# A change to a kernel

A Trainium2 kernel in Tile for eight cores. Each change is traced through the code before it is run; then its result is given, and at the end why.

## The inputs

From the reference program:

~~~python
D_MODEL = 1024
BATCH = 1
SEQ = 1024
DEPTH = 1
CHUNK = 64
Q_BLOCK = 128
POOL_WIDTH = D_MODEL // 2
POOL_WINDOWS = (2, 4, 8, 16)
N_POOL_GROUPS = len(POOL_WINDOWS)
POOL_GROUP = POOL_WIDTH // N_POOL_GROUPS
SB_HEAD_DIM = 64
SB_HEADS = (D_MODEL // 2) // SB_HEAD_DIM
SB_WIDTH = SB_HEADS * SB_HEAD_DIM
IN_WIDTH = POOL_WIDTH + 3 * SB_WIDTH
N_BRANCHES = 2
D_FF = 4 * D_MODEL
RMS_EPS = 1e-6
kernel_name = "hybrid_pool_stickbreak_block"
_drawn_inputs = setup_float32
def setup_float32(seed: int = 0) -> dict:
    key = jax.random.key(0)
    ks = jax.random.split(key, 20)
    f32 = jnp.float32
    nrm = lambda k, shape, fan_in: jax.random.normal(k, shape, f32) * (fan_in ** -0.5)
    gain = lambda k, n: 1.0 + 0.02 * jax.random.normal(k, (n,), f32)
    return {
        "x": jax.random.normal(ks[0], (BATCH, SEQ, D_MODEL), f32),
        "g_pre_mix": gain(ks[1], D_MODEL),
        "w_in": nrm(ks[2], (D_MODEL, IN_WIDTH), D_MODEL),
        "w_pool_mix": nrm(ks[3], (N_POOL_GROUPS, POOL_GROUP, POOL_GROUP), POOL_GROUP),
        "pool_scale": gain(ks[4], POOL_WIDTH),
        "w_br_pool": nrm(ks[5], (POOL_WIDTH, D_MODEL), POOL_WIDTH),
        "w_br_sb": nrm(ks[6], (SB_WIDTH, D_MODEL), SB_WIDTH),
        "w_gate": nrm(ks[7], (D_MODEL, N_BRANCHES * D_MODEL), D_MODEL),
        "b_gate": 0.01 * jax.random.normal(ks[8], (N_BRANCHES * D_MODEL,), f32),
        "w_out": nrm(ks[9], (D_MODEL, D_MODEL), D_MODEL),
        "g_post_mix": gain(ks[10], D_MODEL),
        "g_pre_mlp": gain(ks[11], D_MODEL),
        "w_up": nrm(ks[12], (D_MODEL, D_FF), D_MODEL),
        "w_down": nrm(ks[13], (D_FF, D_MODEL), D_FF),
        "g_post_mlp": gain(ks[14], D_MODEL),
    }
def setup_float32(seed=0):
    import zlib
    import numpy as np
    out = dict(_drawn_inputs(seed))
    spreads = {}
    factors = {'g_pre_mix': 3.071,
     'pool_scale': 13.29,
     'b_gate': 23.428,
     'g_post_mix': 10.557,
     'g_pre_mlp': 37.414,
     'g_post_mlp': 60.537}
    for name, (base, spread) in spreads.items():
        noise = np.random.default_rng([zlib.crc32(name.encode()), seed]).standard_normal(out[name].shape)
        drawn = base * np.exp(spread * noise) if base else spread * noise
        out[name] = __import__('jax').numpy.asarray(drawn.astype(out[name].dtype))
    for name, factor in factors.items():
        out[name] = (out[name] * factor).astype(out[name].dtype)
    return out
def setup_inputs():
    return {k: jnp.asarray(v).astype(jnp.bfloat16) for k, v in setup_float32(0).items()}
~~~

## The kernel

This version passes the check below.

~~~python
import functools
import ml_dtypes
import numpy as np
from concourse import bass, mybir
from concourse.libnrt import (
    TRN2_NUM_CORES_PER_NODE,
    PhysicalAddress,
    get_dma_mask_from_physical,
    logical_to_physical_core_id,
)
from concourse.kernels.custom_comms.operand import DstId, remote_transfer
BF = mybir.dt.bfloat16
FH = mybir.dt.float16
F32 = mybir.dt.float32
FR = mybir.dt.float32r
ACT = mybir.ActivationFunctionType
ALU = mybir.AluOpType
GROUPS = [list(range(8))]
NODE = TRN2_NUM_CORES_PER_NODE
EPS = 1e-6
WINDOWS = (2, 4, 8, 16)
def input_shard_spec():
    return {
        "w_up": (None, "hbm"),
        "w_down": ("hbm", None),
    }
@functools.cache
def _phys(node_id_4):
    return [logical_to_physical_core_id(lg, node_id_4, trn_type="TRN2") for lg in range(NODE)]
def _peers(arm):
    lg = arm.logical
    base = lg - lg % 8
    return _phys(arm.node_id_4)[base:base + 8], lg % 8
def _pick(mask, n, taken):
    es = [e for e in range(16) if (mask & ~taken) >> e & 1][:n]
    assert len(es) == n
    return sum(1 << e for e in es)
@functools.cache
def _spread(me, peers):
    masks = {p: get_dma_mask_from_physical(me, p) for p in peers}
    cross = 0xFFFF
    for m in masks.values():
        cross &= m
    out, taken = {}, 0
    for p in sorted(peers, key=lambda p: bin(masks[p]).count("1")):
        m = masks[p]
        if bin(m).count("1") == 16:
            m = m & ~cross
        out[p] = _pick(m, 2, taken)
        taken |= out[p]
    return out
@functools.cache
def _pair_plan(node_id_4):
    phys_of = [logical_to_physical_core_id(lg, node_id_4, trn_type="TRN2") for lg in range(NODE)]
    out = {}
    for lg, ps in enumerate(phys_of):
        pd = phys_of[lg ^ 1]
        out[ps] = (pd, get_dma_mask_from_physical(ps, pd))
    return out
def _bands():
    t = np.arange(128)
    d = t[None, :] - t[:, None]
    tab = np.zeros((8, 128, 3, 128), np.float32)
    for c in range(8):
        w = WINDOWS[c // 2]
        eye = (d == 0).astype(np.float32)
        near = ((d >= 0) & (d < w)).astype(np.float32)
        tab[c, :, 0] = near / w - eye
        tab[c, :, 1] = ((d + 128 < w) & (d + 128 >= 0)) / w
        tab[c, :, 2] = near / np.minimum(t + 1, w)[None, :] - eye
    return tab.astype(np.float16)
def kernel(tc, ins, outs):
    nc = tc.nc
    x2 = ins["x"][0]
    out = outs[0][0]
    eye = np.eye(128)
    ki, qi = np.arange(128)[:, None], np.arange(128)[None, :]
    c_id16 = nc.inline_tensor(eye.astype(np.float16), name="c_id16")
    cb = np.stack([eye, np.where(ki < qi, 0.0, -1e30)], 1).astype(ml_dtypes.bfloat16)
    c_b = nc.inline_tensor(np.ascontiguousarray(cb), name="c_b")
    tri = np.stack([-(ki >= qi).astype(np.float32), -np.ones((128, 128), np.float32)], 1)
    c_tri = nc.inline_tensor(np.ascontiguousarray(tri), name="c_tri")
    c_band = nc.inline_tensor(_bands(), name="c_band")
    sp = nc.sync.partition_id()
    POOL = [mybir.EngineType.Pool]
    with (
        tc.sbuf_pool(name="const", bufs=1) as cp,
        tc.sbuf_pool(name="wts", bufs=1) as wp,
        tc.sbuf_pool(name="work", bufs=1) as wk,
        tc.sbuf_pool(name="rg", bufs=1) as rg,
        tc.tile_pool(name="psA", bufs=4, space=bass.MemoryType.PSUM) as psA,
        tc.tile_pool(name="psG", bufs=2, space=bass.MemoryType.PSUM) as psG,
        tc.tile_pool(name="psT", bufs=2, space=bass.MemoryType.PSUM) as psT,
    ):
        class Region:
            def __init__(self, base, size):
                self.base, self.size, self.at, self.tags = base, size, base, {}
            def tile(self, shape, dt, name, tag=None, bufs=1):
                n = int(np.prod(shape[1:])) * (2 if dt in (BF, FH) else 4)
                n = (n + 31) // 32 * 32
                if tag in self.tags:
                    off = self.tags[tag]
                else:
                    off = self.at
                    self.at += n * bufs
                    assert self.at <= self.base + self.size, (name, self.at - self.base, self.size)
                    if tag:
                        self.tags[tag] = off
                kw = dict(tag=tag) if tag else {}
                return rg.tile(list(shape), dt, name=name, offset=off, bufs=bufs, **kw)
            def again(self):
                return Region(self.base, self.size)
        KB = 1024
        early = Region(0, 48 * KB)
        attn = Region(48 * KB, 40 * KB)
        gate = Region(88 * KB, 32 * KB)
        def ps(dt=F32, shape=(128, 512)):
            return psA.tile(list(shape), dt, name="ps", tag="ps")
        def pg_(dt=F32, shape=(128, 512)):
            return psG.tile(list(shape), dt, name="pg", tag="pg")
        def psacc(dt=F32, shape=(128, 512)):
            return psT.tile(list(shape), dt, name="acc", tag="acc")
        cbt = cp.tile([128, 2, 128], BF, name="cbt")
        nc.scalar.dma_start(out=cbt[:], in_=c_b[:, :, :])
        idb, mask = cbt[:, 0, :], cbt[:, 1, :]
        xb = []
        wraw = early.tile([128, 8, 256], BF, name="wraw")
        for r in range(8):
            t = early.tile([128, 1024], BF, name=f"xb{r}")
            nc.sync.dma_start(out=t[:], in_=x2[r * 128:(r + 1) * 128, :])
            xb.append(t)
            if r == 3:
                for i in range(4):
                    off = sp * 64 + (0 if i == 3 else 512 * (i + 1))
                    nc.sync.dma_start(
                        out=wraw[:, :, i * 64:(i + 1) * 64],
                        in_=ins["w_in"][:, bass.ds(off, 64)].rearrange("(k p) c -> p k c", p=128),
                    )
                gpre = cp.tile([128, 8], BF, name="gpre")
                nc.scalar.dma_start(out=gpre[:], in_=ins["g_pre_mix"][:].rearrange("(k p) -> p k", p=128))
        xo = wk.tile([128, 1024], BF, name="xo")
        nc.sync.dma_start(out=xo[:], in_=x2[bass.ds(sp * 128, 128), :])
        id16 = cp.tile([128, 128], FH, name="id16")
        nc.scalar.dma_start(out=id16[:], in_=c_id16[:, :])
        trit = cp.tile([128, 2, 128], FR, name="trit")
        nc.scalar.dma_start(out=trit[:].bitcast(F32), in_=c_tri[:, :, :])
        band = cp.tile([128, 3, 128], FH, name="band")
        nc.sync.dma_start(out=band[:], in_=c_band[bass.ds(sp, 1)].rearrange("o p a b -> p (o a) b"))
        wg = gate.tile([128, 8, 2048], BF, name="wg")
        for i in range(4):
            nc.sync.dma_start(
                out=wg[:, :, i * 512:(i + 1) * 512],
                in_=ins["w_gate"][:, i * 512:(i + 1) * 512].rearrange("(k p) c -> p k c", p=128),
            )
        bg = cp.tile([128, 16], BF, name="bg")
        nc.sync.dma_start(out=bg[:], in_=ins["b_gate"][:].rearrange("(m p) -> p m", p=128))
        wmix = wp.tile([128, 4, 128], BF, name="wmix")
        nc.sync.dma_start(out=wmix[:], in_=ins["w_pool_mix"][:, :, :].rearrange("g p d -> p g d"))
        psc = cp.tile([128, 4], BF, name="psc")
        nc.sync.dma_start(out=psc[:], in_=ins["pool_scale"][:].rearrange("(g p) -> p g", p=128))
        wbp = wp.tile([128, 4, 1024], BF, name="wbp")
        nc.sync.dma_start(out=wbp[:], in_=ins["w_br_pool"][:, :].rearrange("(g p) d -> p g d", p=128))
        wbs = wp.tile([128, 4, 1024], BF, name="wbs")
        nc.sync.dma_start(out=wbs[:], in_=ins["w_br_sb"][:, :].rearrange("(g p) d -> p g d", p=128))
        wo = wp.tile([128, 8, 1024], BF, name="wo")
        nc.sync.dma_start(out=wo[:], in_=ins["w_out"][:, :].rearrange("(k p) d -> p k d", p=128))
        gpm = cp.tile([128, 1024], BF, name="gpm")
        nc.sync.dma_start(out=gpm[:], in_=ins["g_post_mix"][:].partition_broadcast(128))
        gpl = cp.tile([128, 8], BF, name="gpl")
        nc.sync.dma_start(out=gpl[:], in_=ins["g_pre_mlp"][:].rearrange("(k p) -> p k", p=128))
        gpo = cp.tile([128, 1024], BF, name="gpo")
        nc.sync.dma_start(out=gpo[:], in_=ins["g_post_mlp"][:].partition_broadcast(128))
        qT = wk.tile([128, 1024], FH, name="qT")
        kT = wk.tile([128, 1024], FH, name="kT")
        nc.gpsimd.memset(qT[64:128, :], 0.0)
        nc.gpsimd.memset(kT[64:128, :], 0.0)
        nhalf = cp.tile([128, 8], F32, name="nhalf")
        nc.gpsimd.memset(nhalf[:], -0.5)
        ones = cp.tile([128, 128], FH, name="ones")
        nc.gpsimd.memset(ones[:], 1.0)
        epsc = cp.tile([128, 2], F32, name="epsc")
        nc.gpsimd.memset(epsc[:, 0:1], EPS)
        nc.gpsimd.memset(epsc[:, 1:2], float(np.log(0.5)))
        def pool_rsqrt(ss, r, m, scale, w):
            nc.gpsimd.tensor_scalar(out=m, in0=ss, scalar1=scale, scalar2=EPS, op0=ALU.mult, op1=ALU.add)
            nc.gpsimd.tensor_tensor(out=r, in0=m, in1=nhalf[:, 0:w], op=ALU.pow)
        def exchange(dst, body, total, sem=0):
            with tc.collective(replica_groups=GROUPS, shared_outs=[dst], sems=2) as cc:
                passed = cc.remote_sem_update_broadcast(cc.sems[1]).ins
                for arm in tc.SwitchCoreId(POOL, n=2 * NODE):
                    body(cc, arm)
                if total is not None:
                    cc.wait_inc(cc.sems[0], total, acquire=[dst])
                cc.wait_inc(cc.sems[1], passed.remote_sem_inc(), acquire=[dst])
        def all_to_all(dst, src):
            def body(cc, arm):
                peers, me = _peers(arm)
                eng = _spread(int(arm) % NODE, tuple(peers))
                lo = 64 * (me % 2)
                cc.remote_dma_fused([
                    remote_transfer(dst_ids=[DstId(rid=arm.pa.rid, pnc=PhysicalAddress.from_phys(p).pnc)],
                                    dma_engine_mask=eng[p], remote_sem=cc.sems[0].sem,
                                    src=src[:, s, :], dst=dst[lo:lo + 64, me // 2, :])
                    for s, p in enumerate(peers)
                ])
            exchange(dst[:], body, 16)
        def pair_send(dst, src):
            def body(cc, arm):
                pd, msk = _pair_plan(arm.node_id_4)[int(arm) % NODE]
                assert msk == 0xFFFF
                cc.remote_dma_fused([
                    remote_transfer(dst_ids=[DstId(rid=arm.pa.rid, pnc=PhysicalAddress.from_phys(pd).pnc)],
                                    dma_engine_mask=msk, remote_sem=cc.sems[0].sem, src=src, dst=dst)
                ])
            exchange(dst, body, 16)
        gpre32 = cp.tile([128, 8], F32, name="gpre32")
        nc.gpsimd.tensor_copy(out=gpre32[:], in_=gpre[:])
        wi = early.tile([128, 8, 256], FH, name="wi")
        for k in range(8):
            nc.gpsimd.tensor_scalar(out=wi[:, k, :], in0=wraw[:, k, :], scalar1=gpre32[:, k:k + 1], scalar2=None, op0=ALU.mult)
        hT = early.tile([128, 8, 1024], BF, name="hT")
        ssx = cp.tile([128, 8], F32, name="ssx")
        msx = cp.tile([128, 8], F32, name="msx")
        rsx = cp.tile([128, 8], F32, name="rsx")
        rb = attn.tile([128, 1024], F32, name="rb")
        vu = wk.tile([128, 8, 128], FH, name="vu")
        op = wk.tile([128, 8, 128], FH, name="op")
        def squares(r, eng):
            junk = early.tile([128, 1024], BF, name="junk", tag="junk", bufs=2)
            src = xb[r] if r < 8 else xo
            dst = ssx[:, r:r + 1] if r < 8 else sso[:]
            if eng == "a":
                nc.scalar.activation(out=junk[:], in_=src[:], func=ACT.Square, accum_out=dst)
            else:
                nc.vector.scalar_tensor_tensor(out=junk[:], in0=src[:], scalar=1.0, in1=src[:], op0=ALU.mult, op1=ALU.mult, accum_out=dst)
        def flip(r):
            pt = pg_(BF, (128, 8, 128))
            for k in range(8):
                nc.tensor.transpose(pt[:, k, :], xb[r][:, k * 128:(k + 1) * 128], idb)
            nc.vector.tensor_copy(out=hT[:, :, r * 128:(r + 1) * 128], in_=pt[:])
        for h in range(2):
            hs = slice(h * 512, (h + 1) * 512)
            for r in range(4 * h, 4 * h + 4):
                flip(r)
                squares(r, "v" if r in (2, 6) else "a")
            r4 = slice(4 * h, 4 * h + 4)
            pool_rsqrt(ssx[:, r4], rsx[:, r4], msx[:, r4], 1.0 / 1024, 4)
            pq = ps()
            for k in range(8):
                nc.tensor.matmul(pq[:], lhsT=wi[:, k, 0:128], rhs=hT[:, k, hs], start=(k == 0), stop=(k == 7))
            dg = early.tile([128, 4, 128], FH, name="dg", tag="dg", bufs=2)
            for r in range(4):
                nc.vector.tensor_scalar(out=dg[:, r, :], in0=id16[:], scalar1=rsx[:, 4 * h + r:4 * h + r + 1], scalar2=None, op0=ALU.mult)
            prb = ps()
            nc.tensor.matmul(prb[:], lhsT=ones[:], rhs=dg[:].rearrange("p a b -> p (a b)"), start=True, stop=True)
            nc.scalar.copy(out=rb[:, hs], in_=prb[:])
            nc.vector.scalar_tensor_tensor(out=qT[0:64, hs], in0=pq[0:64, :], scalar=0.125, in1=rb[0:64, hs], op0=ALU.mult, op1=ALU.mult)
            nc.vector.tensor_tensor(out=kT[0:64, hs], in0=pq[64:128, :], in1=rb[64:128, hs], op=ALU.mult)
            pv = ps(F32, (128, 4, 128))
            for r in range(4):
                rr = 4 * h + r
                for k in range(8):
                    nc.tensor.matmul(pv[:, r, :], lhsT=hT[:, k, rr * 128:(rr + 1) * 128], rhs=wi[:, k, 128:256], start=(k == 0), stop=(k == 7))
            nc.vector.tensor_tensor(out=vu[:, r4, :], in0=pv[:], in1=rsx[:, r4].unsqueeze(2).to_broadcast([128, 4, 128]), op=ALU.mult)
        for h in range(2):
            pp = ps(F32, (128, 4, 128))
            for r in range(4):
                b = 4 * h + r
                nc.tensor.matmul(pp[:, r, :], lhsT=vu[:, b, :], rhs=band[:, 2 if b == 0 else 0, :], start=True, stop=(b == 0))
                if b:
                    nc.tensor.matmul(pp[:, r, :], lhsT=vu[:, b - 1, :], rhs=band[:, 1, :], start=False, stop=True)
            nc.vector.tensor_copy(out=op[64:128, 4 * h:4 * h + 4, :], in_=pp[64:128])
        poR = wk.tile([128, 4, 128], FH, name="poR")
        all_to_all(poR, op[64:128])
        sso = cp.tile([128, 1], F32, name="sso")
        mso = cp.tile([128, 1], F32, name="mso")
        rso = cp.tile([128, 1], F32, name="rso")
        squares(8, "v")
        pool_rsqrt(sso[:], rso[:], mso[:], 1.0 / 1024, 1)
        hn = early.tile([128, 1024], FH, name="hn")
        nc.gpsimd.tensor_scalar(out=hn[:], in0=xo[:], scalar1=rso[:], scalar2=None, op0=ALU.mult)
        hTo = wk.tile([128, 8, 128], FH, name="hTo")
        pt = pg_(FH, (128, 8, 128))
        for k in range(8):
            nc.tensor.transpose(pt[:, k, :], hn[:, k * 128:(k + 1) * 128], id16[:])
        nc.vector.tensor_tensor(out=hTo[:], in0=pt[:], in1=gpre32[:].unsqueeze(2).to_broadcast([128, 8, 128]), op=ALU.mult)
        def zmat(pz, j, q0, n, diag, last):
            nc.tensor.matmul(pz[:, 0:n], lhsT=kT[:, j * 128:(j + 1) * 128], rhs=qT[:, q0:q0 + n], start=True, stop=False if (diag or not last) else True, skip_group_check=True)
            if diag:
                nc.tensor.matmul(pz[:, 0:128], lhsT=idb, rhs=mask, start=False, stop=last, skip_group_check=True)
        blocks = []
        for h in range(2):
            for j in range(4 * h + 3, -1, -1):
                q0 = max(128 * j, 512 * h)
                blocks.append((h, j, q0, 512 * (h + 1) - q0, j >= 4 * h))
        L, S = {}, {}
        for h, j, q0, n, diag in blocks:
            pz = ps()
            zmat(pz, j, q0, n, diag, True)
            lp = attn.tile([128, n], FR, name=f"L{h}_{j}")
            nc.scalar.activation(out=lp[:], in_=pz[:, 0:n], func=ACT.Softplus)
            L[h, j] = lp
            if j > 0:
                fresh = 128 if diag else 0
                if n == fresh:
                    S[h, j] = lp
                    continue
                s = attn.tile([128, n], FR, name=f"S{h}_{j}")
                if fresh:
                    nc.vector.tensor_copy(out=s[:, 0:128], in_=lp[:, 0:128].bitcast(F32))
                prev = S[h, j + 1]
                nc.vector.tensor_tensor(out=s[:, fresh:n], in0=lp[:, fresh:n].bitcast(F32), in1=prev[:, :].bitcast(F32), op=ALU.add)
                S[h, j] = s
        for h in range(2):
            po = psacc()
            nj = 4 * h + 4
            for j in range(nj):
                q0 = max(128 * j, 512 * h)
                n = 512 * (h + 1) - q0
                diag = j >= 4 * h
                pz = ps()
                zmat(pz, j, q0, n, diag, False)
                lastblk = j == nj - 1
                nc.tensor.matmul(pz[:, 0:n], lhsT=trit[:, 0, :], rhs=L[h, j][:], start=False, stop=lastblk, skip_group_check=True)
                if not lastblk:
                    fresh = 128 if diag else 0
                    nc.tensor.matmul(pz[:, fresh:n], lhsT=trit[:, 1, :], rhs=S[h, j + 1][:], start=False, stop=True, skip_group_check=True)
                at = attn.tile([128, 512], FH, name="at", tag="at", bufs=4)
                nc.scalar.activation(out=at[:, 0:n], in_=pz[:, 0:n], func=ACT.Exp)
                c0 = q0 - 512 * h
                nc.tensor.matmul(po[:, c0:512], lhsT=vu[:, j, :], rhs=at[:, 0:n], start=(j == 0), stop=lastblk, skip_group_check=True)
            nc.vector.tensor_copy(out=op[0:64, 4 * h:4 * h + 4, :], in_=po[0:64, :].rearrange("p (a b) -> p a b", a=4))
        oR = wk.tile([128, 4, 128], FH, name="oR")
        all_to_all(oR, op[0:64])
        bg32 = cp.tile([128, 16], F32, name="bg32")
        nc.gpsimd.tensor_copy(out=bg32[:], in_=bg[:])
        psc32 = cp.tile([128, 4], F32, name="psc32")
        nc.gpsimd.tensor_copy(out=psc32[:], in_=psc[:])
        gpl32 = cp.tile([128, 8], F32, name="gpl32")
        nc.gpsimd.tensor_copy(out=gpl32[:], in_=gpl[:])
        tg = wk.tile([128, 16, 128], F32, name="tg")
        for c in range(4):
            sl = slice(c * 4, (c + 1) * 4)
            pg = pg_(F32, (128, 4, 128))
            for m in range(4):
                mm = c * 4 + m
                for k in range(8):
                    nc.tensor.matmul(pg[:, m, :], lhsT=wg[:, k, mm * 128:(mm + 1) * 128], rhs=hTo[:, k, :], start=(k == 0), stop=(k == 7))
            nc.vector.tensor_tensor(out=tg[:, sl, :], in0=pg[:], in1=bg32[:, sl].unsqueeze(2).to_broadcast([128, 4, 128]), op=ALU.add)
            tanh = nc.scalar.activation(out=tg[:, sl, :], in_=tg[:, sl, :], func=ACT.Tanh, scale=0.5)
        early2 = early.again()
        gate2 = gate.again()
        attn2 = attn.again()
        wu = early2.tile([128, 8, 2048], FH, name="wu")
        for i in range(4):
            nc.sync.dma_start(
                out=wu[:, 2 * i:2 * i + 2, :].bitcast(BF),
                in_=ins["w_up"][i * 256:(i + 1) * 256, :].rearrange("(k p) c -> p k c", p=128),
            )
        wd = attn2.tile([128, 16, 1024], BF, name="wd")
        for i in range(4):
            nc.sync.dma_start(
                out=wd[:, i * 4:(i + 1) * 4, :],
                in_=ins["w_down"][i * 512:(i + 1) * 512, :].rearrange("(k p) c -> p k c", p=128),
            )
        pm = pg_(F32, (128, 4, 128))
        for g in range(4):
            nc.tensor.matmul(pm[:, g, :], lhsT=wmix[:, g, :], rhs=poR[:, g, :], start=True, stop=True)
        ym = wk.tile([128, 4, 128], FH, name="ym")
        nc.vector.tensor_tensor(out=ym[:], in0=pm[:], in1=psc32[:].unsqueeze(2).to_broadcast([128, 4, 128]), op=ALU.mult)
        mp = wk.tile([128, 8, 128], F32, name="mp")
        for c in range(2):
            py = pg_(F32, (128, 4, 128))
            for m in range(4):
                mm = c * 4 + m
                for g in range(4):
                    nc.tensor.matmul(py[:, m, :], lhsT=wbp[:, g, mm * 128:(mm + 1) * 128], rhs=ym[:, g, :], start=(g == 0), stop=(g == 3))
            sl = slice(c * 4, (c + 1) * 4)
            nc.vector.scalar_tensor_tensor(out=mp[:, sl, :], in0=tg[:, sl, :], scalar=1.0, in1=py[:], op0=ALU.add, op1=ALU.mult)
        mT = wk.tile([128, 8, 128], FH, name="mT")
        ms = early2.tile([128, 8, 128], F32, name="ms")
        for c in range(2):
            py = ps(F32, (128, 4, 128))
            for m in range(4):
                mm = c * 4 + m
                for g in range(4):
                    nc.tensor.matmul(py[:, m, :], lhsT=wbs[:, g, mm * 128:(mm + 1) * 128], rhs=oR[:, g, :], start=(g == 0), stop=(g == 3))
            sl = slice(c * 4, (c + 1) * 4)
            nc.vector.scalar_tensor_tensor(out=ms[:, sl, :], in0=tg[:, 8 + c * 4:8 + (c + 1) * 4, :], scalar=1.0, in1=py[:], op0=ALU.add, op1=ALU.mult)
            nc.vector.tensor_tensor(out=mT[:, sl, :], in0=ms[:, sl, :], in1=mp[:, sl, :], op=ALU.add)
        pmx = [psacc(), psacc()]
        for n in range(2):
            for m in range(8):
                nc.tensor.matmul(pmx[n][:], lhsT=mT[:, m, :], rhs=wo[:, m, n * 512:(n + 1) * 512], start=(m == 0), stop=(m == 7))
        stat = cp.tile([128, 16], F32, name="stat")
        def sq(i, p):
            jk = gate2.tile([128, 512], F32, name="jk", tag="jk", bufs=2)
            nc.scalar.activation(out=jk[:], in_=p, func=ACT.Square, accum_out=stat[:, i:i + 1])
        tm = gate2.tile([128, 1024], F32, name="tm")
        x1h = gate2.tile([128, 1024], FH, name="x1h")
        x1 = gate2.tile([128, 1024], F32, name="x1")
        for n in range(2):
            sl = slice(n * 512, (n + 1) * 512)
            sq(n, pmx[n][:])
            nc.vector.tensor_tensor(out=tm[:, sl], in0=pmx[n][:], in1=gpm[:, sl], op=ALU.mult)
        nc.vector.tensor_tensor(out=stat[:, 2:3], in0=stat[:, 0:1], in1=stat[:, 1:2], op=ALU.add)
        nc.scalar.activation(out=stat[:, 3:4], in_=stat[:, 2:3], func=ACT.Ln, scale=0.25 / 1024, bias=epsc[:, 0:1])
        nc.scalar.activation(out=stat[:, 4:5], in_=stat[:, 3:4], func=ACT.Exp, scale=-0.5, bias=epsc[:, 1:2])
        h2T = gate2.tile([128, 8, 128], FH, name="h2T")
        for n in range(2):
            sl = slice(n * 512, (n + 1) * 512)
            nc.vector.scalar_tensor_tensor(out=x1h[:, sl], in0=tm[:, sl], scalar=stat[:, 4:5], in1=xo[:, sl], op0=ALU.mult, op1=ALU.add)
            pt = pg_(FH, (128, 4, 128))
            for k in range(4):
                nc.tensor.transpose(pt[:, k, :], x1h[:, (4 * n + k) * 128:(4 * n + k + 1) * 128], id16[:])
            if n == 0:
                nc.scalar.copy(out=h2T[:, 0:4, :], in_=pt[:])
            else:
                nc.vector.tensor_copy(out=h2T[:, 4:8, :], in_=pt[:])
        h2P = gate2.tile([128, 8, 128], FH, name="h2P")
        pair_send(h2P[:], h2T[:])
        for n in range(2):
            sl = slice(n * 512, (n + 1) * 512)
            nc.vector.scalar_tensor_tensor(out=x1[:, sl], in0=tm[:, sl], scalar=stat[:, 4:5], in1=xo[:, sl], op0=ALU.mult, op1=ALU.add)
            sq(5 + n, x1[:, sl])
        nc.vector.tensor_tensor(out=stat[:, 7:8], in0=stat[:, 5:6], in1=stat[:, 6:7], op=ALU.add)
        nc.scalar.activation(out=stat[:, 8:9], in_=stat[:, 7:8], func=ACT.Ln, scale=1.0 / 1024, bias=epsc[:, 0:1])
        nc.scalar.activation(out=stat[:, 9:10], in_=stat[:, 8:9], func=ACT.Exp, scale=-2.0)
        nc.vector.tensor_scalar(out=stat[:, 9:10], in0=stat[:, 9:10], scalar1=1.0 / 1024, scalar2=None, op0=ALU.mult)
        nc.vector.tensor_scalar(out=stat[:, 10:11], in0=stat[:, 8:9], scalar1=-1.0, scalar2=None, op0=ALU.mult)
        for k in range(8):
            nc.vector.tensor_scalar(out=wu[:, k, :], in0=wu[:, k, :].bitcast(BF), scalar1=gpl32[:, k:k + 1], scalar2=None, op0=ALU.mult)
        aT = gate2.tile([128, 2, 16, 128], BF, name="aT")
        for w, src in ((0, h2T), (1, h2P)):
            for c in range(4):
                pa_ = ps(F32, (128, 4, 128))
                for m in range(4):
                    mm = c * 4 + m
                    for k in range(8):
                        nc.tensor.matmul(pa_[:, m, :], lhsT=wu[:, k, mm * 128:(mm + 1) * 128], rhs=src[:, k, :], start=(k == 0), stop=(k == 7))
                ar = early2.tile([128, 4, 128], F32, name="ar", tag="ar", bufs=2)
                nc.scalar.activation(out=ar[:], in_=pa_[:], func=ACT.Relu)
                nc.vector.tensor_tensor(out=aT[:, w, c * 4:(c + 1) * 4, :], in0=ar[:], in1=ar[:], op=ALU.mult)
        snd = early2.tile([128, 1024], F32, name="snd")
        rcv = attn2.tile([128, 1024], F32, name="rcv")
        ff = wk.tile([128, 1024], F32, name="ff")
        t2 = wk.tile([128, 1024], F32, name="t2")
        for w in (1, 0):
            for n in range(2):
                sl = slice(n * 512, (n + 1) * 512)
                p = psacc()
                for m in range(16):
                    nc.tensor.matmul(p[:], lhsT=aT[:, w, m, :], rhs=wd[:, m, sl], start=(m == 0), stop=(m == 15))
                if w == 1:
                    nc.vector.tensor_copy(out=snd[:, sl], in_=p[:])
                else:
                    nc.vector.tensor_tensor(out=ff[:, sl], in0=p[:], in1=rcv[:, sl], op=ALU.add)
                    sq(11 + n, ff[:, sl])
                    nc.vector.tensor_tensor(out=t2[:, sl], in0=ff[:, sl], in1=gpo[:, sl], op=ALU.mult)
            if w == 1:
                pair_send(rcv[:], snd[:])
        nc.vector.tensor_tensor(out=stat[:, 13:14], in0=stat[:, 11:12], in1=stat[:, 12:13], op=ALU.add)
        nc.scalar.activation(out=stat[:, 14:15], in_=stat[:, 13:14], func=ACT.Ln, scale=stat[:, 9:10], bias=epsc[:, 0:1])
        nc.scalar.activation(out=stat[:, 15:16], in_=stat[:, 14:15], func=ACT.Exp, scale=-0.5, bias=stat[:, 10:11])
        every = early.again().tile([128, 8, 1024], BF, name="every")
        res = wk.tile([128, 1024], BF, name="res")
        for n in range(2):
            sl = slice(n * 512, (n + 1) * 512)
            nc.vector.scalar_tensor_tensor(out=res[:, sl], in0=t2[:, sl], scalar=stat[:, 15:16], in1=x1[:, sl], op0=ALU.mult, op1=ALU.add)
        with tc.collective(replica_groups=GROUPS, shared_outs=[every[:]], sems=1) as cc:
            inc = cc.remote_dma_broadcast_einops(every[:], res[:], remote_sem=cc.sems[0], repeat="R p f -> S p R f")
            cc.wait_inc(cc.sems[0], inc, acquire=[every[:]])
        nc.sync.dma_start(out=out.rearrange("(r p) f -> p r f", p=128), in_=every[:])
~~~

## The check

Each version is built for the chip and then run in the instruction-level simulator with its race detector on. The run must end, and the outputs must be finite and agree with the reference within bounds. A version can fail by a data race, a semaphore race, a deadlock, NaN or inf, wrong values, a read of memory that it has not written, or a refusal by the build. The simulator fills memory that was never written with NaN and refuses most reads of bytes that still belong to an earlier tile. Tile gives a tile its slot at its first write; tiles of one tag take their slots in the order in which the code first writes them, while other ready work may be reordered; a deadlock over slots is found when the kernel is built.

## Change 1, to the kernel above

~~~diff
--- before.py
+++ after.py
@@ -123,51 +123,59 @@
         cbt = cp.tile([128, 2, 128], BF, name="cbt")
         nc.scalar.dma_start(out=cbt[:], in_=c_b[:, :, :])
         idb, mask = cbt[:, 0, :], cbt[:, 1, :]
+        gpre = cp.tile([128, 8], BF, name="gpre")
+        nc.scalar.dma_start(out=gpre[:], in_=ins["g_pre_mix"][:].rearrange("(k p) -> p k", p=128))
+        id16 = cp.tile([128, 128], FH, name="id16")
+        nc.scalar.dma_start(out=id16[:], in_=c_id16[:, :])
         xb = []
         wraw = early.tile([128, 8, 256], BF, name="wraw")
         for r in range(8):
             t = early.tile([128, 1024], BF, name=f"xb{r}")
             nc.sync.dma_start(out=t[:], in_=x2[r * 128:(r + 1) * 128, :])
             xb.append(t)
-            if r == 3:
+            if r == 1:
                 for i in range(4):
                     off = sp * 64 + (0 if i == 3 else 512 * (i + 1))
                     nc.sync.dma_start(
                         out=wraw[:, :, i * 64:(i + 1) * 64],
                         in_=ins["w_in"][:, bass.ds(off, 64)].rearrange("(k p) c -> p k c", p=128),
                     )
-                gpre = cp.tile([128, 8], BF, name="gpre")
-                nc.scalar.dma_start(out=gpre[:], in_=ins["g_pre_mix"][:].rearrange("(k p) -> p k", p=128))
         xo = wk.tile([128, 1024], BF, name="xo")
         nc.sync.dma_start(out=xo[:], in_=x2[bass.ds(sp * 128, 128), :])
-        id16 = cp.tile([128, 128], FH, name="id16")
-        nc.scalar.dma_start(out=id16[:], in_=c_id16[:, :])
         trit = cp.tile([128, 2, 128], FR, name="trit")
-        nc.scalar.dma_start(out=trit[:].bitcast(F32), in_=c_tri[:, :, :])
+        nc.sync.dma_start(out=trit[:].bitcast(F32), in_=c_tri[:, :, :])
         band = cp.tile([128, 3, 128], FH, name="band")
         nc.sync.dma_start(out=band[:], in_=c_band[bass.ds(sp, 1)].rearrange("o p a b -> p (o a) b"))
-        wg = gate.tile([128, 8, 2048], BF, name="wg")
-        for i in range(4):
-            nc.sync.dma_start(
-                out=wg[:, :, i * 512:(i + 1) * 512],
-                in_=ins["w_gate"][:, i * 512:(i + 1) * 512].rearrange("(k p) c -> p k c", p=128),
-            )
         bg = cp.tile([128, 16], BF, name="bg")
         nc.sync.dma_start(out=bg[:], in_=ins["b_gate"][:].rearrange("(m p) -> p m", p=128))
+        psc = cp.tile([128, 4], BF, name="psc")
+        nc.sync.dma_start(out=psc[:], in_=ins["pool_scale"][:].rearrange("(g p) -> p g", p=128))
+        gpl = cp.tile([128, 8], BF, name="gpl")
+        nc.sync.dma_start(out=gpl[:], in_=ins["g_pre_mlp"][:].rearrange("(k p) -> p k", p=128))
+        wg = gate.tile([128, 8, 2048], BF, name="wg")
+        for i in range(8):
+            nc.sync.dma_start(
+                out=wg[:, :, i * 256:(i + 1) * 256],
+                in_=ins["w_gate"][:, i * 256:(i + 1) * 256].rearrange("(k p) c -> p k c", p=128),
+            )
         wmix = wp.tile([128, 4, 128], BF, name="wmix")
         nc.sync.dma_start(out=wmix[:], in_=ins["w_pool_mix"][:, :, :].rearrange("g p d -> p g d"))
-        psc = cp.tile([128, 4], BF, name="psc")
-        nc.sync.dma_start(out=psc[:], in_=ins["pool_scale"][:].rearrange("(g p) -> p g", p=128))
+        def rows(tile, src, n, per):
+            out_ = []
+            for i in range(0, n, per):
+                d = nc.sync.dma_start(
+                    out=tile[:, i:i + per, :], in_=src[i * 128:(i + per) * 128, :].rearrange("(k p) c -> p k c", p=128)
+                )
+                out_.append(d)
+            return out_
         wbp = wp.tile([128, 4, 1024], BF, name="wbp")
-        nc.sync.dma_start(out=wbp[:], in_=ins["w_br_pool"][:, :].rearrange("(g p) d -> p g d", p=128))
+        rows(wbp, ins["w_br_pool"], 4, 2)
         wbs = wp.tile([128, 4, 1024], BF, name="wbs")
-        nc.sync.dma_start(out=wbs[:], in_=ins["w_br_sb"][:, :].rearrange("(g p) d -> p g d", p=128))
+        rows(wbs, ins["w_br_sb"], 4, 2)
         wo = wp.tile([128, 8, 1024], BF, name="wo")
-        nc.sync.dma_start(out=wo[:], in_=ins["w_out"][:, :].rearrange("(k p) d -> p k d", p=128))
+        rows(wo, ins["w_out"], 8, 2)
         gpm = cp.tile([128, 1024], BF, name="gpm")
         nc.sync.dma_start(out=gpm[:], in_=ins["g_post_mix"][:].partition_broadcast(128))
-        gpl = cp.tile([128, 8], BF, name="gpl")
-        nc.sync.dma_start(out=gpl[:], in_=ins["g_pre_mlp"][:].rearrange("(k p) -> p k", p=128))
         gpo = cp.tile([128, 1024], BF, name="gpo")
         nc.sync.dma_start(out=gpo[:], in_=ins["g_post_mlp"][:].partition_broadcast(128))
         qT = wk.tile([128, 1024], FH, name="qT")
@@ -215,9 +223,13 @@
             exchange(dst, body, 16)
         gpre32 = cp.tile([128, 8], F32, name="gpre32")
         nc.gpsimd.tensor_copy(out=gpre32[:], in_=gpre[:])
+        bg32 = cp.tile([128, 16], F32, name="bg32")
+        psc32 = cp.tile([128, 4], F32, name="psc32")
+        gpl32 = cp.tile([128, 8], F32, name="gpl32")
+        nc.scalar.preload_act_table_set("softplus")
         wi = early.tile([128, 8, 256], FH, name="wi")
         for k in range(8):
-            nc.gpsimd.tensor_scalar(out=wi[:, k, :], in0=wraw[:, k, :], scalar1=gpre32[:, k:k + 1], scalar2=None, op0=ALU.mult)
+            nc.vector.tensor_scalar(out=wi[:, k, :], in0=wraw[:, k, :], scalar1=gpre32[:, k:k + 1], scalar2=None, op0=ALU.mult)
         hT = early.tile([128, 8, 1024], BF, name="hT")
         ssx = cp.tile([128, 8], F32, name="ssx")
         msx = cp.tile([128, 8], F32, name="msx")
@@ -238,30 +250,34 @@
             for k in range(8):
                 nc.tensor.transpose(pt[:, k, :], xb[r][:, k * 128:(k + 1) * 128], idb)
             nc.vector.tensor_copy(out=hT[:, :, r * 128:(r + 1) * 128], in_=pt[:])
-        for h in range(2):
-            hs = slice(h * 512, (h + 1) * 512)
-            for r in range(4 * h, 4 * h + 4):
-                flip(r)
-                squares(r, "v" if r in (2, 6) else "a")
-            r4 = slice(4 * h, 4 * h + 4)
-            pool_rsqrt(ssx[:, r4], rsx[:, r4], msx[:, r4], 1.0 / 1024, 4)
-            pq = ps()
+        def project(g):
+            cs, r2 = slice(g * 256, (g + 1) * 256), slice(2 * g, 2 * g + 2)
+            pool_rsqrt(ssx[:, r2], rsx[:, r2], msx[:, r2], 1.0 / 1024, 2)
+            pq = ps(F32, (128, 256))
             for k in range(8):
-                nc.tensor.matmul(pq[:], lhsT=wi[:, k, 0:128], rhs=hT[:, k, hs], start=(k == 0), stop=(k == 7))
-            dg = early.tile([128, 4, 128], FH, name="dg", tag="dg", bufs=2)
-            for r in range(4):
-                nc.vector.tensor_scalar(out=dg[:, r, :], in0=id16[:], scalar1=rsx[:, 4 * h + r:4 * h + r + 1], scalar2=None, op0=ALU.mult)
-            prb = ps()
+                nc.tensor.matmul(pq[:], lhsT=wi[:, k, 0:128], rhs=hT[:, k, cs], start=(k == 0), stop=(k == 7))
+            dg = early.tile([128, 2, 128], FH, name="dg", tag="dg", bufs=2)
+            for r in range(2):
+                nc.vector.tensor_scalar(out=dg[:, r, :], in0=id16[:], scalar1=rsx[:, 2 * g + r:2 * g + r + 1], scalar2=None, op0=ALU.mult)
+            prb = ps(F32, (128, 256))
             nc.tensor.matmul(prb[:], lhsT=ones[:], rhs=dg[:].rearrange("p a b -> p (a b)"), start=True, stop=True)
-            nc.scalar.copy(out=rb[:, hs], in_=prb[:])
-            nc.vector.scalar_tensor_tensor(out=qT[0:64, hs], in0=pq[0:64, :], scalar=0.125, in1=rb[0:64, hs], op0=ALU.mult, op1=ALU.mult)
-            nc.vector.tensor_tensor(out=kT[0:64, hs], in0=pq[64:128, :], in1=rb[64:128, hs], op=ALU.mult)
-            pv = ps(F32, (128, 4, 128))
-            for r in range(4):
-                rr = 4 * h + r
+            nc.scalar.copy(out=rb[:, cs], in_=prb[:])
+            nc.vector.scalar_tensor_tensor(out=qT[0:64, cs], in0=pq[0:64, :], scalar=0.125, in1=rb[0:64, cs], op0=ALU.mult, op1=ALU.mult)
+            nc.vector.tensor_tensor(out=kT[0:64, cs], in0=pq[64:128, :], in1=rb[64:128, cs], op=ALU.mult)
+            pv = ps(F32, (128, 2, 128))
+            for r in range(2):
+                rr = 2 * g + r
                 for k in range(8):
                     nc.tensor.matmul(pv[:, r, :], lhsT=hT[:, k, rr * 128:(rr + 1) * 128], rhs=wi[:, k, 128:256], start=(k == 0), stop=(k == 7))
-            nc.vector.tensor_tensor(out=vu[:, r4, :], in0=pv[:], in1=rsx[:, r4].unsqueeze(2).to_broadcast([128, 4, 128]), op=ALU.mult)
+            nc.vector.tensor_tensor(out=vu[:, r2, :], in0=pv[:], in1=rsx[:, r2].unsqueeze(2).to_broadcast([128, 2, 128]), op=ALU.mult)
+        for g in range(4):
+            for r in (2 * g, 2 * g + 1):
+                flip(r)
+                squares(r, "a")
+            project(g)
+        nc.gpsimd.tensor_copy(out=bg32[:], in_=bg[:])
+        nc.gpsimd.tensor_copy(out=psc32[:], in_=psc[:])
+        nc.gpsimd.tensor_copy(out=gpl32[:], in_=gpl[:])
         for h in range(2):
             pp = ps(F32, (128, 4, 128))
             for r in range(4):
@@ -275,10 +291,10 @@
         sso = cp.tile([128, 1], F32, name="sso")
         mso = cp.tile([128, 1], F32, name="mso")
         rso = cp.tile([128, 1], F32, name="rso")
-        squares(8, "v")
+        squares(8, "a")
         pool_rsqrt(sso[:], rso[:], mso[:], 1.0 / 1024, 1)
         hn = early.tile([128, 1024], FH, name="hn")
-        nc.gpsimd.tensor_scalar(out=hn[:], in0=xo[:], scalar1=rso[:], scalar2=None, op0=ALU.mult)
+        nc.vector.tensor_scalar(out=hn[:], in0=xo[:], scalar1=rso[:], scalar2=None, op0=ALU.mult)
         hTo = wk.tile([128, 8, 128], FH, name="hTo")
         pt = pg_(FH, (128, 8, 128))
         for k in range(8):
@@ -332,12 +348,6 @@
             nc.vector.tensor_copy(out=op[0:64, 4 * h:4 * h + 4, :], in_=po[0:64, :].rearrange("p (a b) -> p a b", a=4))
         oR = wk.tile([128, 4, 128], FH, name="oR")
         all_to_all(oR, op[0:64])
-        bg32 = cp.tile([128, 16], F32, name="bg32")
-        nc.gpsimd.tensor_copy(out=bg32[:], in_=bg[:])
-        psc32 = cp.tile([128, 4], F32, name="psc32")
-        nc.gpsimd.tensor_copy(out=psc32[:], in_=psc[:])
-        gpl32 = cp.tile([128, 8], F32, name="gpl32")
-        nc.gpsimd.tensor_copy(out=gpl32[:], in_=gpl[:])
         tg = wk.tile([128, 16, 128], F32, name="tg")
         for c in range(4):
             sl = slice(c * 4, (c + 1) * 4)
@@ -348,21 +358,22 @@
                     nc.tensor.matmul(pg[:, m, :], lhsT=wg[:, k, mm * 128:(mm + 1) * 128], rhs=hTo[:, k, :], start=(k == 0), stop=(k == 7))
             nc.vector.tensor_tensor(out=tg[:, sl, :], in0=pg[:], in1=bg32[:, sl].unsqueeze(2).to_broadcast([128, 4, 128]), op=ALU.add)
             tanh = nc.scalar.activation(out=tg[:, sl, :], in_=tg[:, sl, :], func=ACT.Tanh, scale=0.5)
+        order = mybir.DependencyInfo(mybir.DependencyClass.NoSync, mybir.DependencyReason.DATA)
+        table = nc.scalar.preload_act_table_set("natural_log_exp_and_others")
+        tc.add_manual_dep(table.ins, tanh.ins.name, order, reason="after the last tanh")
         early2 = early.again()
         gate2 = gate.again()
         attn2 = attn.again()
+        arrived = cp.tile([1, 1], FH, name="arrived")
+        gatekeeper = nc.gpsimd.tensor_copy(out=arrived[:], in_=oR[0:1, 0, 0:1])
         wu = early2.tile([128, 8, 2048], FH, name="wu")
-        for i in range(4):
-            nc.sync.dma_start(
-                out=wu[:, 2 * i:2 * i + 2, :].bitcast(BF),
-                in_=ins["w_up"][i * 256:(i + 1) * 256, :].rearrange("(k p) c -> p k c", p=128),
-            )
         wd = attn2.tile([128, 16, 1024], BF, name="wd")
-        for i in range(4):
-            nc.sync.dma_start(
-                out=wd[:, i * 4:(i + 1) * 4, :],
-                in_=ins["w_down"][i * 512:(i + 1) * 512, :].rearrange("(k p) c -> p k c", p=128),
-            )
+        held = []
+        for i in range(8):
+            held.append(nc.sync.dma_start(out=wu[:, i, :].bitcast(BF), in_=ins["w_up"][i * 128:(i + 1) * 128, :]))
+        held += rows(wd, ins["w_down"], 16, 2)
+        for d in held:
+            tc.add_manual_dep(d.ins, gatekeeper.ins.name, mybir.DependencyInfo(mybir.DependencyClass.Sync, mybir.DependencyReason.DATA), reason="after the exchange")
         pm = pg_(F32, (128, 4, 128))
         for g in range(4):
             nc.tensor.matmul(pm[:, g, :], lhsT=wmix[:, g, :], rhs=poR[:, g, :], start=True, stop=True)
@@ -395,28 +406,27 @@
         stat = cp.tile([128, 16], F32, name="stat")
         def sq(i, p):
             jk = gate2.tile([128, 512], F32, name="jk", tag="jk", bufs=2)
-            nc.scalar.activation(out=jk[:], in_=p, func=ACT.Square, accum_out=stat[:, i:i + 1])
-        tm = gate2.tile([128, 1024], F32, name="tm")
-        x1h = gate2.tile([128, 1024], FH, name="x1h")
+            a = nc.scalar.activation(out=jk[:], in_=p, func=ACT.Square, accum_out=stat[:, i:i + 1])
+            tc.add_manual_dep(a.ins, table.ins.name, order, reason="table first")
+        tm = gate2.tile([128, 1024], FH, name="tm")
         x1 = gate2.tile([128, 1024], F32, name="x1")
+        h2T = gate2.tile([128, 8, 128], FH, name="h2T")
+        dgs = gate2.tile([128, 128], FH, name="dgs")
         for n in range(2):
             sl = slice(n * 512, (n + 1) * 512)
             sq(n, pmx[n][:])
             nc.vector.tensor_tensor(out=tm[:, sl], in0=pmx[n][:], in1=gpm[:, sl], op=ALU.mult)
+        hps = [pg_(F32, (128, 4, 128)) for n in range(2)]
+        for k in range(8):
+            nc.tensor.matmul(hps[k // 4][:, k % 4, :], lhsT=xo[:, k * 128:(k + 1) * 128], rhs=idb, start=True, stop=False, skip_group_check=True)
         nc.vector.tensor_tensor(out=stat[:, 2:3], in0=stat[:, 0:1], in1=stat[:, 1:2], op=ALU.add)
         nc.scalar.activation(out=stat[:, 3:4], in_=stat[:, 2:3], func=ACT.Ln, scale=0.25 / 1024, bias=epsc[:, 0:1])
         nc.scalar.activation(out=stat[:, 4:5], in_=stat[:, 3:4], func=ACT.Exp, scale=-0.5, bias=epsc[:, 1:2])
-        h2T = gate2.tile([128, 8, 128], FH, name="h2T")
-        for n in range(2):
-            sl = slice(n * 512, (n + 1) * 512)
-            nc.vector.scalar_tensor_tensor(out=x1h[:, sl], in0=tm[:, sl], scalar=stat[:, 4:5], in1=xo[:, sl], op0=ALU.mult, op1=ALU.add)
-            pt = pg_(FH, (128, 4, 128))
-            for k in range(4):
-                nc.tensor.transpose(pt[:, k, :], x1h[:, (4 * n + k) * 128:(4 * n + k + 1) * 128], id16[:])
-            if n == 0:
-                nc.scalar.copy(out=h2T[:, 0:4, :], in_=pt[:])
-            else:
-                nc.vector.tensor_copy(out=h2T[:, 4:8, :], in_=pt[:])
+        nc.vector.tensor_scalar(out=dgs[:], in0=id16[:], scalar1=stat[:, 4:5], scalar2=None, op0=ALU.mult)
+        for k in range(8):
+            nc.tensor.matmul(hps[k // 4][:, k % 4, :], lhsT=tm[:, k * 128:(k + 1) * 128], rhs=dgs[:], start=False, stop=True, skip_group_check=True)
+        nc.scalar.copy(out=h2T[:, 0:4, :], in_=hps[0][:])
+        nc.vector.tensor_copy(out=h2T[:, 4:8, :], in_=hps[1][:])
         h2P = gate2.tile([128, 8, 128], FH, name="h2P")
         pair_send(h2P[:], h2T[:])
         for n in range(2):
@@ -444,6 +454,9 @@
         snd = early2.tile([128, 1024], F32, name="snd")
         rcv = attn2.tile([128, 1024], F32, name="rcv")
         ff = wk.tile([128, 1024], F32, name="ff")
+        halves = [wk.tile([128, 8, 512], BF, name=f"half{n}") for n in range(2)]
+        for h in halves:
+            nc.gpsimd.memset(h[:], 0.0)
         t2 = wk.tile([128, 1024], F32, name="t2")
         for w in (1, 0):
             for n in range(2):
@@ -462,12 +475,27 @@
         nc.vector.tensor_tensor(out=stat[:, 13:14], in0=stat[:, 11:12], in1=stat[:, 12:13], op=ALU.add)
         nc.scalar.activation(out=stat[:, 14:15], in_=stat[:, 13:14], func=ACT.Ln, scale=stat[:, 9:10], bias=epsc[:, 0:1])
         nc.scalar.activation(out=stat[:, 15:16], in_=stat[:, 14:15], func=ACT.Exp, scale=-0.5, bias=stat[:, 10:11])
-        every = early.again().tile([128, 8, 1024], BF, name="every")
         res = wk.tile([128, 1024], BF, name="res")
         for n in range(2):
             sl = slice(n * 512, (n + 1) * 512)
             nc.vector.scalar_tensor_tensor(out=res[:, sl], in0=t2[:, sl], scalar=stat[:, 15:16], in1=x1[:, sl], op0=ALU.mult, op1=ALU.add)
-        with tc.collective(replica_groups=GROUPS, shared_outs=[every[:]], sems=1) as cc:
-            inc = cc.remote_dma_broadcast_einops(every[:], res[:], remote_sem=cc.sems[0], repeat="R p f -> S p R f")
-            cc.wait_inc(cc.sems[0], inc, acquire=[every[:]])
-        nc.sync.dma_start(out=out.rearrange("(r p) f -> p r f", p=128), in_=every[:])
+        with tc.collective(replica_groups=GROUPS, shared_outs=[h[:] for h in halves], sems=3) as cc:
+            passed = cc.remote_sem_update_broadcast(cc.sems[2]).ins
+            for n in range(2):
+                for arm in tc.SwitchCoreId(POOL, n=2 * NODE):
+                    peers, me = _peers(arm)
+                    if me:
+                        cc.remote_dma_fused([
+                            remote_transfer(dst_ids=[DstId(rid=arm.pa.rid, pnc=PhysicalAddress.from_phys(peers[0]).pnc)],
+                                            dma_engine_mask=get_dma_mask_from_physical(peers[me], peers[0]), remote_sem=cc.sems[n].sem,
+                                            src=res[:, n * 512:(n + 1) * 512], dst=halves[n][:, me, :])
+                        ])
+                    else:
+                        got = sum(bin(get_dma_mask_from_physical(p, peers[0])).count("1") for p in peers[1:])
+                        cc.wait_inc(cc.sems[n], got, acquire=[halves[n][:]])
+            cc.wait_inc(cc.sems[2], passed.remote_sem_inc(), acquire=[h[:] for h in halves])
+        view = out.rearrange("(r p) f -> p r f", p=128)
+        nc.scalar.dma_start(out=out[0:128, :], in_=res[:])
+        for n in range(2):
+            sl = slice(n * 512, (n + 1) * 512)
+            nc.sync.dma_start(out=view[:, 1:8, sl], in_=halves[n][:, 1:8, :])
~~~

### Trace

1. The diff, in order.
   - Loads: `gpre` and `id16` move ahead of the `xb` loop, and `wraw` loads at `r == 1`. `trit` moves to the sync queue, `wg` loads in eight pieces of 256 columns, and `rows` splits `wbp`, `wbs` and `wo`.
   - Preparation: `bg32`, `psc32` and `gpl32` are created earlier, an activation table preload is added, and `wi` is scaled on VectorE.
   - Projection: `project(g)` works on 256 columns (`ps` tag, `dg` tag). All squares move to ScalarE, and `hn` to VectorE.
   - A second table preload gets a manual order. `arrived` and `gatekeeper` hold the `wu` and `wd` loads.
   - `tm` becomes fp16 and `x1h` goes. `hps` (two `psG` banks) and `dgs` form `h2T` by matmul.
   - `halves` replaces `every`. The last collective has three semaphores and sends to peer 0 only.

2. Loads. `rows(wo, ..., 8, 2)` runs i = 0, 2, 4, 6. At i = 0 it takes source rows 0:256 into `tile[:, 0:2, :]`, at i = 4 rows 512:768 into 4:6, at i = 6 rows 768:1024 into 6:8. For `wd`, i ends at 14 with rows 1792:2048, and 16 slots are covered. The eight `wg` pieces start at 0, 256, ..., 1792 and end at 2048. `wu` takes one 128-row block per i, 0 to 7, each `[128, 2048]`. Every byte that was loaded is still loaded, and `gpl` and `psc` are still written before their copies.

3. `project(g)`. For g = 0, `cs` = 0:256 and `r2` = 0:2, and blocks 0 and 1 were flipped just before. For g = 2, `cs` = 512:768 with rows 4 and 5. For g = 3, 768:1024 with rows 6 and 7. `rb`, `qT`, `kT` and `vu` are covered in full. Does a start in `pv` clear an unfinished sum? Region r = 0 runs k = 0..7 to its stop before r = 1 starts. The clear drops bits and not data, and nothing is added to region 0 afterwards. This closes on the order of the loop `for r in range(2)` around `for k in range(8)`.

4. Tags and operands. `dg` is now `[128, 2, 128]` fp16, 512 bytes per buffer instead of 1024, so `early` shrinks from its exact 48 KiB. `wi` reads `gpre32`, written by the Pool copy from the loaded `gpre`. `hn` uses `rso` as an fp32 pointer scalar on VectorE, with fp16 output to SBUF. `squares(8, "a")` writes `sso`, a name bound before the call. These are legal operands.

5. Gatekeeper. `gatekeeper` reads `oR[0:1, 0, 0:1]`, written by the second all-to-all. The held loads depend on it with a Sync class. Can that close a cycle? The exchange needs `op[0:64]`, which comes from `at` and `vu`. None of those needs `wu` or `wd`, and the Pool copy needs none of the held loads. No cycle. The table preload follows the last tanh, and `sq` follows the preload; tanh needs neither. Whether the string `"softplus"` is an accepted set name is not shown.

6. Space. The regions end at 120 KiB = 122880. `wts`: 1024 + 8192 + 8192 + 16384 = 33792. `const` adds up to about 7552. `work` was 39936, and `halves` adds 2 × 8192, giving 56320. The sum is 220544 bytes if every tile keeps its own bytes. The active size is 229376; after a 16 KiB descriptor scratch about 208 KiB remain. The sum fits the former and exceeds the latter by about 7,600. How `sbuf_pool` places named tiles and whether the scratch is reserved in this build are not printed. The suspicion stays open as a possible refusal.

7. `hps`, first pass. `hps = [pg_(F32, (128, 4, 128)) for n in range(2)]` gives two tiles of 4 × 128 × 4 = 2048 bytes, one full bank each. The tag has two buffers, and the earlier `pg` tiles have readers that finish. The first pass is `matmul(hps[k // 4][:, k % 4, :], lhsT=xo[...], rhs=idb, start=True, stop=False, skip_group_check=True)`. Does each start leave its neighbours' written bits alone? The Trainium skill's page "PSUM — Partial Sum Buffer" says that a first matmul clears the bits of the whole 2 KiB bank over the quadrants it writes, whichever columns it writes. By hand for bank 0, all 128 partitions:
   - k = 0: clears the bank, writes columns 0:128, bits set on 0:128.
   - k = 1: clears the bank, 0:128 included; bits set on 128:256 only.
   - k = 2: bits on 256:384 only.
   - k = 3: bits on 384:512 only.
   
   Bank 1 behaves the same for k = 4..7, leaving bits on k = 7's columns alone. The data of all eight blocks is still there.

8. `hps`, second pass. The line is `lhsT=tm[:, k * 128:(k + 1) * 128], rhs=dgs[:], start=False, stop=True`. A matmul without start adds where the bit is set and overwrites where it is clear.
   - k = 0: bits on 0:128 are clear, so the x block is replaced by the scaled `tm` block.
   - k = 1 and k = 2: the same.
   - k = 3: the bits are set, so the add takes place.
   - k = 4, 5, 6 overwrite, k = 7 adds.
   
   So `h2T` holds x + mix only in blocks 3 and 7, and mix alone in the other six. Does anything reset the bits between the passes? Between them stand `stat` work and the `dgs` write. VectorE and ScalarE do not change the bits, and any other matmul uses another bank while `hps` is live. PE matmuls start and complete in program order, and `dgs` holds back only the second pass. No printed line rescues it. `skip_group_check=True` is a builder option and does not alter the flags.

9. Is the lost term big enough? `g_post_mix` is scaled by 10.557 and follows an RMS norm, so the mix term has rms about 10.6, while x has rms about 1. Six of eight blocks lose x, about 8 % of `h2T` in relative rms. The MLP applies a squared ReLU, which roughly doubles a relative error in its input. Its normalised output is multiplied by `g_post_mlp` near 60, against an output of comparable size. The normalisation scale cannot remove an error that differs in direction. `x1` itself keeps x on its VectorE path, so `stat[:, 7:8]` is right while `h2T` is not. An error of several units on values near 60 is far beyond bf16 rounding. The values stay finite.

10. Other parts of that block. `tm` in fp16 has magnitudes well under 65504. Operands pair bf16 with bf16 (`xo`, `idb`) and fp16 with fp16 (`tm`, `dgs`). `dgs` is diagonal, so `tm.T @ dgs` scales column t by token t's factor, which is the intended transpose.

11. The last collective. For me = 1..7, two sends go to `halves[n][:, me, :]`, 128 × 512 on both sides. Core 0 waits `got`, the sum of the seven mask populations. The all-to-all counts eight sends of two engines as 16, so a send adds its mask population and the counts agree. `sems[0]` and `sems[1]` are each met only at the full sum, and `sems[2]` takes only the broadcast. The memsets come before the collective and `halves` is in `shared_outs`, so the peers' writes follow them. Cores 1 to 7 store their own `res` and zeros, which is finite. Whether their outputs are compared is not shown; core 0's rows are complete: 0:128 from `res`, the rest from slots 1..7.

12. Weighing. The lost accumulation in `hps` holds on every schedule and every core, and raises no error by itself. The space total is an earlier candidate, and it rests on placement and a reservation that the printed lines do not settle. The output of the other cores would point to the same kind of failure. The forecast is finite but wrong values, from `start=True` on all eight first-pass matmuls followed by `start=False` in the same banks.

Verdict before the run: it gives wrong values (chance of passing: 5 in 100).

### Result

The version was refused by the build.

~~~text
ValueError: Not enough space for pool "rg" with 120 kb per partition, max_allocated=0 in MemoryType.SB. There was 112.46875 kb per partition left
Pool allocated at kernel.py:113
~~~

## Trying a fix

Step 6 holds: pool "rg" needs 120 kb and 112.46875 kb is left, 7712 bytes short. The 16384 bytes of `halves` in `work` tip it; the rows of `early` where `every` lay can carry them. Steps 7 and 8 also hold: each `hps` bank needs a single start.

~~~diff
--- before.py
+++ after.py
@@ -419,5 +419,5 @@
         hps = [pg_(F32, (128, 4, 128)) for n in range(2)]
         for k in range(8):
-            nc.tensor.matmul(hps[k // 4][:, k % 4, :], lhsT=xo[:, k * 128:(k + 1) * 128], rhs=idb, start=True, stop=False, skip_group_check=True)
+            nc.tensor.matmul(hps[k // 4][:, k % 4, :], lhsT=xo[:, k * 128:(k + 1) * 128], rhs=idb, start=(k % 4 == 0), stop=False, skip_group_check=True)
         nc.vector.tensor_tensor(out=stat[:, 2:3], in0=stat[:, 0:1], in1=stat[:, 1:2], op=ALU.add)
         nc.scalar.activation(out=stat[:, 3:4], in_=stat[:, 2:3], func=ACT.Ln, scale=0.25 / 1024, bias=epsc[:, 0:1])
@@ -455,5 +455,6 @@
         rcv = attn2.tile([128, 1024], F32, name="rcv")
         ff = wk.tile([128, 1024], F32, name="ff")
-        halves = [wk.tile([128, 8, 512], BF, name=f"half{n}") for n in range(2)]
+        early3 = early.again()
+        halves = [early3.tile([128, 8, 512], BF, name=f"half{n}") for n in range(2)]
         for h in halves:
             nc.gpsimd.memset(h[:], 0.0)
~~~

Moving 16384 bytes out of `work` leaves about 8672 to spare. `halves` covers bytes 0:16384, under `wu` alone in `early2`, so its memsets wait for the up projection, which needs nothing from them. One start per bank clears all four blocks' bits; the other x blocks overwrite and every `tm` block adds. That relies on queue order. Open risks are the count of the last collective and the zero rows stored on cores 1 to 7. Chance of passing: 77 in 100.

The patched version passed the check.

The run confirms the patched version on the check, not on a chip. The patch cures both faults that the cause names: `rg` fits, and each `hps` bank has one start. It gives up only the freedom of the two Pool memsets to run before the last read of `wu`. No run shows the wrong values that the start hunk prevents.

## Why change 1 failed

Capacity decides: all SBUF pools open at once must fit about 208 KiB, the usable size on the Trainium skill's page "SBUF — State Buffer". `every` protected the kernel before the change, because it reused bytes of `early` inside `rg`. Of the message's shortfall, 160 bytes are not explained by the printed code.

The second rule is that page's PSUM counterpart: a start clears the bits of the whole bank over the quadrants it writes, so none may come while another sum in that bank and those quadrants still has a matmul to add. In `hps` all four sums of a bank are open at once, so only the bank's first matmul may carry it.

On a chip. The build refuses this version, so no program exists and nothing reaches a chip.

The trace in hindsight. Step 6 reached 220544, within 160 bytes of what the message implies, found that it exceeds the usable size by about 7,600, and left the case open because the placement and the scratch "are not printed". The SBUF page gives the usable size after the scratch, and `bufs=1` with distinct names leaves nothing in `work` to share, so the sum pointed firmly at a refusal. Step 12 then ranked a run-time fault above a refusal that comes before any run.

Steps 7 and 8 name a second fault, sound by the PSUM page, but its wrong values were not run.

Step 11 says "Core 0 waits `got`". `cc.wait_inc` executes nothing by default; later accesses of the `acquire=` buffers wait for the count. The open question there, whether the outputs of cores 1 to 7 are compared, did not stop the patched version from passing with their zero rows.

To carry over. When a change adds tiles to one SBUF pool and drops a tile from a region of fixed size, count the drop as zero and compare the sum of all pools open at once with about 208 KiB, not 224 KiB. An excess found this way ranks before any wrong value.
